# A change to a kernel

A Trainium2 kernel in Tile. Each change is traced through the code before it is run; then its result is given, and at the end why.

## The inputs

From the reference program:

~~~python
D_MODEL = 1024
BATCH = 1
SEQ = 256
DEPTH = 2
MIX_WIDTH = D_MODEL
LRU_WIDTH = MIX_WIDTH // 2
LRU_BLOCKS = 8
LRU_BLOCK_DIM = LRU_WIDTH // LRU_BLOCKS
CONV_WIDTH = 4
LRU_C = 8.0
N_HEADS = 8
HEAD_DIM = (MIX_WIDTH - LRU_WIDTH) // N_HEADS
N_KV = 2
Q_PER_KV = N_HEADS // N_KV
NSA_WIDTH = N_HEADS * HEAD_DIM
KV_WIDTH = N_KV * HEAD_DIM
N_BRANCHES = 3
CMP_BLOCK = 32
CMP_STRIDE = 16
SEL_BLOCK = 64
SEL_TOPN = 16
WINDOW = 512
Q_BLOCK = 128
FORCE_BONUS = 1e4
NEG = -1e30
PEER_HEADS = 8
PEER_KEYS = 128
PEER_TOPK = 16
PEER_KEY_DIM = 128
N_EXPERTS = PEER_KEYS * PEER_KEYS
PEER_CHUNK = 512
IN_SPLITS = (LRU_WIDTH, LRU_WIDTH, NSA_WIDTH, KV_WIDTH, KV_WIDTH, KV_WIDTH, KV_WIDTH, KV_WIDTH, KV_WIDTH, N_HEADS * N_BRANCHES)
IN_COLS = sum(IN_SPLITS)
ALPHA = (2 * DEPTH) ** 0.25
BETA = (8 * DEPTH) ** -0.25
LN_EPS = 1e-5
DEPTH_2 = 1
GRID_W = 64
CTX_LEN = 256
EPS = 1e-6
N_MOD = 6
MLA_V = 128
MLA_HEADS = D_MODEL // MLA_V
MLA_NOPE = 128
MLA_ROPE = 64
ROPE_BASE = 10000.0
def setup_inputs(seed=0):
    out = dict(first_inputs(seed))
    for name, value in second_inputs(seed + 1).items():
        if name != "x":
            out[name + "_2"] = value
    return out
def setup_inputs(seed=0):
    import zlib
    import numpy as np
    out = dict(_drawn_inputs(seed))
    spreads = {}
    factors = {'lru_ba': 8.0,
     'lru_bx': 7.646,
     'cmp_pos_k': 7.918,
     'cmpk_b1': 8.0,
     'cmpk_b2': 200.0,
     'cmpv_b1': 3.554,
     'gn_lru_g': 3.535,
     'gn_nsa_g': 3.478,
     'ctx_2': 3.578,
     'norm_mix_g_2': 8.0,
     'mla_q_norm_g_2': 8.0,
     'mla_kv_norm_g_2': 8.0,
     'hg_lb_logits_2': 4.856,
     'hg_norm_g_2': 6.984,
     'norm_ffn_g_2': 16.516,
     'b_router_2': 33.584,
     'b_gate_up_2': 64.0,
     'b_down_2': 200.0,
     'final_norm_g_2': 27.806}
    for name, (base, spread) in spreads.items():
        noise = np.random.default_rng([zlib.crc32(name.encode()), seed]).standard_normal(out[name].shape)
        drawn = base * np.exp(spread * noise) if base else spread * noise
        out[name] = jnp.asarray(drawn.astype(out[name].dtype))
    for name, factor in factors.items():
        out[name] = (out[name] * factor).astype(out[name].dtype)
    return out
~~~

## The kernel

This version passes the check below. Parts that the changes do not touch are left out, as marked.

~~~python
import math
import numpy as np
from contextlib import ExitStack
import concourse.bass as bass
import concourse.tile as tile
from concourse import mybir
FT = mybir.dt.float32
FR = mybir.dt.float32r
BF = mybir.dt.bfloat16
I32 = mybir.dt.int32
U32 = mybir.dt.uint32
AF = mybir.ActivationFunctionType
# ... lines 13 to 46 left out
def consts():
# ... lines 48 to 62 left out
    for tc in range(2):
        t = tc * 128 + p
        dd = t[:, None] - ce[None, :]
        ok = (dd >= 0) & (np.arange(16) < 15)[None, :]
        for h in range(8):
            bc[:, tc, h, :] = np.where(ok, -slopes[h] * np.abs(dd), -BIG)
# ... lines 69 to 79 left out
def const_array():
    cs = {k: np.asarray(v, np.float32) for k, v in consts().items()}
    off = 0
    for k, v in cs.items():
        CI[k] = (off, v.shape[1]); off += v.shape[1]
    return np.ascontiguousarray(np.concatenate(list(cs.values()), 1))
CONSTS = const_array()
def host_first(i):
    o = {}
    i = {k: np.asarray(v) for k, v in i.items()}
    for l in range(L):
        w, b = i["w_in"][l], i["b_in"][l]
        o[f"w1t{l}"] = cols_T(w[:, CT1])
# ... lines 93 to 107 left out
        for n in ("k", "v"):
            cw.append(i[f"cmp{n}_w1"][l].reshape(16, 128, 64).transpose(1, 0, 2).reshape(128, 1024))
# ... lines 110 to 113 left out
        o[f"wo1{l}"] = _f(np.concatenate([wo[:512], wo[512:][QPERM]], 0)).reshape(8, 128, 1024)
        o[f"wq{l}"] = cols_T(i["peer_wq"][l])
        o[f"sk{l}"] = _f(i["peer_subkeys"][l].transpose(2, 0, 1)).reshape(128, 256)
        o[f"pu{l}"] = _f(i["peer_u"][l].reshape(128, 128, 8, 128).transpose(0, 3, 2, 1)).reshape(128, 128, 1024)
        o[f"pv{l}"] = _f(i["peer_v"][l]).reshape(128, 128, 1024)
# ... lines 119 to 138 left out
def hg_masks():
# ... lines 140 to 145 left out
    m.append(s_ == t_)
    return np.ascontiguousarray(np.stack(m, 1).astype(np.float32)).reshape(128, 15 * 128)
def host_second(i):
# ... lines 149 to 151 left out
    o["w2t"] = cols_T(w[:, CT2])
# ... lines 153 to 178 left out
class Stream:
    def __init__(s, k, pool, nraw, nsp):
        s.k, s.nc = k, k.nc
        s.plan, s.loaded, s.ready, s.taken, s.tiles = [], 0, 0, 0, {}
        s.raw, s.spl = [], []
        s.buffers(pool, nraw, nsp)
    def buffers(s, pool, nraw, nsp):
        s.raw += [(pool, s.k.nm("wr")) for _ in range(nraw)]
        s.spl += [(pool, s.k.nm("ws")) for _ in range(nsp)]
    def add(s, key, ap, n=1024, eng="v", split=True):
        s.plan.append((key, ap, n, eng, split))
    def _load(s):
        key, ap, n, eng, split = s.plan[s.loaded]
        b = s.raw.pop(0)
        r = b[0].tile([128, 1024], FT, tag=b[1], bufs=1, name=s.k.nm("wr"))
        s.nc.sync.dma_start(r[:, :n], ap)
        s.tiles[s.loaded] = [r, b, None, None, None]
        s.loaded += 1
    def _split(s):
        key, ap, n, eng, split = s.plan[s.ready]
        t = s.tiles[s.ready]
        if split:
            b = t[4] = s.spl.pop(0)
            t[2], t[3] = (b[0].tile([128, 1024], FR, tag=b[1] + x, bufs=1, name=s.k.nm("w" + x)) for x in "hl")
            s.nc.scalar.activation(t[2][:, :n], t[0][:, :n], AF.Copy)
            e = s.nc.vector if eng == "v" else s.nc.gpsimd
            e.tensor_tensor(t[3][:, :n], t[0][:, :n], t[2][:, :n].bitcast(FT), OP.subtract)
            s.raw.append(t[1])
        s.ready += 1
    def pump(s):
        while True:
            if s.raw and s.loaded < len(s.plan):
                s._load()
            elif s.ready < s.loaded and (s.spl or not s.plan[s.ready][4]):
# ... lines 213 to 227 stand in the diff
        return (t[2], t[3]) if s.plan[i][4] else t[0]
class K:
    def __init__(s, ctx, tc, aps, nraw=4, nsp=3):
        s.tc, s.nc, s.aps, s.ctx = tc, tc.nc, aps, ctx
        s.cp = ctx.enter_context(tc.tile_pool(reuse_waits="tile", name="cp", bufs=1))
        s.st = ctx.enter_context(tc.tile_pool(reuse_waits="tile", name="st", bufs=1))
        s.ps = ctx.enter_context(tc.tile_pool(reuse_waits="tile", name="ps", bufs=1, space=PSUM))
        s.uid = 0
# ... lines 236 to 242 stand in the diff
        return s.ps.tile([128, 512], FT, tag="A", bufs=3, name=s.nm("A"))
    def F(s):
        return s.ps.tile([128, 512], FT, tag="F", bufs=1, name=s.nm("F"))
    def A4(s):
# ... lines 247 to 254 stand in the diff
        s.odd = s.two and not s.odd
        return s.H() if s.odd else s.ps.tile([128, 512], FT, tag="C", bufs=1, name=s.nm("C"))
    def H(s):
        return s.ps.tile([128, 512], FT, tag="H", bufs=1, name=s.nm("H"))
    def nm(s, n):
        s.uid += 1
        return f"{n}_{s.uid}"
    def split2(s, h, l, src, scale=None):
        if scale is None:
            s.nc.scalar.activation(h, src, AF.Copy)
            s.nc.vector.tensor_tensor(l, src, h.bitcast(FT), OP.subtract)
        else:
            s.nc.scalar.activation(h, src, AF.Copy, scale=scale)
            s.nc.vector.scalar_tensor_tensor(l, src, scale, h.bitcast(FT), op0=OP.mult, op1=OP.subtract)
    def mm3(s, out, a, b, first, last):
        mm = s.nc.tensor.matmul
        mm(out, a[0], b[0], start=first, stop=False)
        mm(out, a[0], b[1], start=False, stop=False)
        mm(out, a[1], b[0], start=False, stop=last)
    def proj_T(s, w, xT, out, kk=8):
        for k in range(kk):
            ks = slice(k * 128, k * 128 + 128)
            s.mm3(out, (w[0][:, ks], w[1][:, ks]), (xT[0][:, k], xT[1][:, k]), k == 0, k == kk - 1)
# ... lines 278 to 287 left out
    def to_T(s, x, xT, ts=(0, 1)):
        for t in ts:
# ... lines 290 to 310 left out
    def bcast(s, pool, ap, n, tag, bufs=1):
# ... lines 312 to 314 left out
    def prepare(s, pool):
        V, S = s.nc.vector, s.nc.scalar
        s.lru = []
        for l in range(L):
            def tl(shape, name):
                return pool.tile(shape, FT, name=f"{name}{l}")
            o = V1["ba"][0]
            vec = tl([128, 12], "lvec")
            s.nc.gpsimd.dma_start(vec, s.aps[f"vec1{l}"][:, o:o + 12])
            ba, bx, lam = (vec[:, 4 * n:4 * n + 4] for n in range(3))
            sp = tl([128, 4], "sp")
            zt = tl([128, 4], "zt")
            zw = tl([128, 4], "zw")
            S.activation(zt, lam, AF.Abs)
            S.activation(zt, zt, AF.Exp, scale=-1.0)
            V.tensor_scalar(zw, zt, 2.0, None, op0=OP.add)
            V.reciprocal(zw, zw)
            V.tensor_tensor(zw, zw, zt, OP.mult)
            V.tensor_tensor(zt, zw, zw, OP.mult)
            V.memset(sp, 2.0 / 17)
            for n in (15, 13, 11, 9, 7, 5, 3, 1):
                V.tensor_tensor(sp, sp, zt, OP.mult)
                V.tensor_scalar(sp, sp, 2.0 / n, None, op0=OP.add)
            V.tensor_tensor(sp, sp, zw, OP.mult)
            V.tensor_scalar(zt, lam, -1.0, 0.0, op0=OP.mult, op1=OP.max)
            V.tensor_tensor(sp, sp, zt, OP.add)
            V.tensor_scalar(sp, sp, -2.0, None, op0=OP.mult)
            hb = tl([128, 2, 4], "hb")
            V.tensor_scalar(hb[:, 0], ba, 0.5, None, op0=OP.mult)
            V.tensor_scalar(hb[:, 1], bx, 0.5, None, op0=OP.mult)
            s.lru.append((sp, hb))
# ... lines 346 to 352 stand in the diff
        for c in (6, 7, 8, 9, 10, 14, 11, 15, 12, 16, 13, 17):
            s.add(("w1t", l, c), a[f"w1t{l}"][c])
        for k in range(8):
            s.add(("wo1", l, k), a[f"wo1{l}"][k])
    def mixer1(s, l, x, xT, xT2):
        nc, tc, a = s.nc, s.tc, s.aps
        mm, V, S = nc.tensor.matmul, nc.vector, nc.scalar
        with tc.tile_pool(reuse_waits="tile", name=f"mx{l}", bufs=1) as sb:
            def tl(shape, name, dt=FT, bufs=1):
                return sb.tile(shape, dt, tag=name, bufs=bufs, name=s.nm(name))
            vec = tl([128, NV1], "vec")
            nc.gpsimd.dma_start(vec, a[f"vec1{l}"])
            v1 = {k: vec[:, o:o + n] for k, (o, n) in V1.items()}
            ex = ExitStack()
            eb = ex.enter_context(tc.tile_pool(reuse_waits="tile", name=f"mc{l}", bufs=1))
            def te(shape, name, bufs=1):
                return eb.tile(shape, FT, tag=name, bufs=bufs, name=s.nm(name))
            cpos = te([128, 2, 16], "cpos")
            nc.gpsimd.dma_start(cpos.rearrange("p a b -> p (a b)"), a[f"cpos{l}"])
# ... lines 372 to 383 left out
            for c in range(4):
                p = s.A()
                s.proj_T(s.take(("w1t", l, c)), xT, p[:, :256])
# ... lines 387 to 396 left out
            for n in range(2):
# ... lines 398 to 402 left out
                if n == 0:
                    p2 = s.C()
                    mm(p2[:, :32], cw2[:, 0:128], hid, start=True, stop=True)
                    V.memset(kcT, 0.0)
                    for g in range(2):
                        r = slice(64 * g, 64 * g + 64)
                        S.activation(kcT[r, g], p2[r, 16 * g:16 * g + 16], AF.Identity, bias=v1["kb2"][r])
                else:
                    hx = te([64, 2, 4, 16], "hx")
                    V.tensor_copy(hx, hid.rearrange("p (g c) -> p g c", g=2)[:, :, None, :].to_broadcast([64, 2, 4, 16]))
                    p2 = s.C()
                    mm(p2[:, :64], hx.rearrange("p a b c -> p (a b c)"), cw2[:, 128:192], start=True, stop=True)
                    vc = te([128, 64], "vc")
                    V.tensor_tensor(vc, p2[:, :64], bn[:, NN1:NN1 + 64], OP.add)
                    for j in range(4):
                        for e in range(2):
                            V.tensor_scalar(vcb[j][:, e * 64:e * 64 + 64], vc, s.c["hm"][:, j + 4 * e:j + 4 * e + 1], None, op0=OP.mult)
            ex.close()
            kT = []
            for n in range(2):
                p = s.A()
# ... lines 424 to 429 stand in the diff
                for kk in range(3 if n < 2 else 2):
                    k = 3 * n + kk
                    ws = slice(kk * NN1, kk * NN1 + NN1)
                    for t in range(2):
                        ts = slice(t * 128, t * 128 + 128)
                        s.mm3(pn[t][:, :NN1], (xT[0][:, k, ts], xT[1][:, k, ts]), (w[0][:, ws], w[1][:, ws]), k == 0, k == 7)
            vn = tl([128, 2, NN1], "vn")
            for t in range(2):
                V.tensor_tensor(vn[:, t], pn[t][:, :NN1], bn[:, :NN1], OP.add)
            gt = tl([128, 2, 24], "gt")
            S.activation(gt, vn[:, :, 256:280], AF.Tanh, scale=0.5)
            V.tensor_scalar(gt, gt, 0.5, 0.5, op0=OP.mult, op1=OP.add)
            qT = tl([128, 4, 256], "qT")
            for j in range(4):
                p = s.A()
                s.proj_T(s.take(("w1t", l, 6 + j)), xT, p[:, :256])
                V.tensor_scalar(qT[:, j], p[:, :256], bias(6 + j), 0.125, op0=OP.add, op1=OP.mult)
            pc = s.B()
# ... lines 448 to 472 left out
            yn = [tl([128, 4, 256], f"y{n}", FR) for n in range(4)]
# ... lines 474 to 476 left out
            def lru(c):
# ... lines 478 to 480 left out
                s.proj_T(s.take(("w1t", l, 10 + c)), xT, p[:, :256])
# ... lines 482 to 507 left out
                s.proj_T(s.take(("w1t", l, 14 + c)), xT, p[:, :256])
# ... lines 509 to 514 left out
            ab = ex.enter_context(tc.tile_pool(reuse_waits="tile", name=f"ma{l}", bufs=1))
            def attn(j):
                po = s.C()
                mm(po[:, :256], vcb[j], pcT, start=True, stop=False, skip_group_check=True)
                at = ab.tile([128, 4, 384], FT, tag="at", bufs=2, name=s.nm("at"))
                for b in range(2):
                    for e in range(2):
                        h = j + 4 * e
                        r = slice(64 * e, 64 * e + 64)
# ... lines 524 to 553 left out
            def fin(n, c, y):
# ... lines 555 to 557 left out
                else:
                    sq = tl([128, 256], "sq", bufs=2)
                    S.activation(sq, y, AF.Square)
                    nc.gpsimd.tensor_tensor(ysq[:, n], ysq[:, n], sq, OP.add)
                s.split2(yn[2 * n][:, c], yn[2 * n + 1][:, c], y, scale=g)
            for j in range(4):
                po = attn(j)
                fin(1, j, po[:, :256])
                lru(j)
            ex.close()
            lp = ex.enter_context(tc.tile_pool(reuse_waits="tile", name=f"ml{l}", bufs=1))
            ln_g = s.bcast(lp, a[f"rows1{l}"][0:1], D, "ln_g")
            ln_b = s.bcast(lp, a[f"rows1{l}"][1:2], D, "ln_b")
            pss = s.C()
            for n in range(2):
                for t in range(2):
                    mm(pss[:, 2 * n + t:2 * n + t + 1], ysq[:, n, t * 128:t * 128 + 128], s.c["ones"][:, 0:1], start=True, stop=True)
            V.tensor_scalar(ss, pss[:, 0:4], 1.0 / 512, LN_EPS, op0=OP.mult, op1=OP.add)
            rs = tl([128, 4], "rs")
# ... lines 577 to 589 stand in the diff
                for t in range(2):
                    for d in range(2):
                        dd = slice(d * 512, d * 512 + 512)
# ... lines 593 to 603 stand in the diff
            s.add(("pv", l, i), a[f"pv{l}"][i])
            if i + s.LEAD < 128:
                s.add(("pu", l, i + s.LEAD), a[f"pu{l}"][i + s.LEAD])
    def top16(s, vals, idx, src, scr):
        V = s.nc.vector
        V.max(vals[:, 0:8], src)
        V.max_index(idx[:, 0:8], vals[:, 0:8], src)
        V.match_replace(scr, vals[:, 0:8], src, -3e38)
        V.max(vals[:, 8:16], scr)
        V.max_index(idx[:, 8:16], vals[:, 8:16], scr)
    def peer(s, l, x, xT, xT2, after=lambda: None):
        nc, tc, a = s.nc, s.tc, s.aps
        mm, V, S, P = nc.tensor.matmul, nc.vector, nc.scalar, nc.gpsimd
        with ExitStack() as es:
            sb = es.enter_context(tc.tile_pool(reuse_waits="tile", name=f"pe{l}", bufs=1))
            dp = es.enter_context(tc.tile_pool(reuse_waits="tile", name=f"pd{l}", bufs=1, space=DRAM))
            g1 = ExitStack()
            gs = g1.enter_context(tc.tile_pool(reuse_waits="tile", name=f"pg{l}", bufs=1))
            def tl(shape, name, dt=FT, bufs=1, pool=sb):
                return pool.tile(shape, dt, tag=name, bufs=bufs, name=s.nm(name))
# ... lines 624 to 628 left out
            def phase1(i):
                w = s.take(("pu", l, i))
                p = s.B()
                s.proj_T(w, xT, p[:, :256])
                gls[i] = tl([128, 256], "gl", bufs=s.LEAD + 2)
                S.activation(gls[i], p[:, :256], AF.Gelu_apprx_tanh)
            sc = [tl([128, 16, 128], f"sc{t}", pool=gs) for t in range(2)]
            for c4 in range(4):
                qs = tl([128, 4, 256], "qs", bufs=1, pool=gs)
                for cc in range(4):
                    p = s.A()
                    s.proj_T(s.take(("wq", l, 4 * c4 + cc)), xT, p[:, :256])
# ... lines 641 to 648 left out
            for t in range(2):
                ts = slice(t * 128, t * 128 + 128)
# ... lines 651 to 698 left out
                    nc.tensor.transpose(p[:, n * 128:n * 128 + 128], src, s.ident)
                for n, dst in enumerate((eaT, ebT, gT)):
                    S.activation(dst[:, ts], p[:, n * 128:n * 128 + 128], AF.Copy)
                for b in range(8 * t, 8 * t + 8):
                    sg = tl([128, 128, 16], "sg", bufs=2, pool=gs)
                    for q in range(2):
                        t0 = b * 16 + q * 8
                        oa = tl([128, 8, 128], "oa", bufs=2, pool=gs)
                        ob = tl([128, 8, 128], "ob", bufs=2, pool=gs)
                        for o, e in ((oa, eaT), (ob, ebT)):
                            V.tensor_tensor(o, iota[:, None, :].to_broadcast([128, 8, 128]), e[:, t0:t0 + 8, None].to_broadcast([128, 8, 128]), OP.is_equal)
                        P.tensor_tensor(oa, oa, gT[:, t0:t0 + 8, None].to_broadcast([128, 8, 128]), OP.mult)
                        for r in range(2):
                            p = s.A()
                            for u in range(4):
                                mm(p[:, u * 128:u * 128 + 128], ob[:, 4 * r + u], oa[:, 4 * r + u], start=True, stop=True)
                            S.activation(sg[:, :, q * 8 + 4 * r:q * 8 + 4 * r + 4], p.rearrange("p (u e) -> p e u", u=4), AF.Copy)
                    P.dma_start(gd[b], sg)
# ... lines 717 to 738 stand in the diff
                    after()
                if i in (98, 104, 110):
                    s.step()
            sb = es.enter_context(tc.tile_pool(reuse_waits="tile", name=f"pl{l}", bufs=1))
            ln_g = s.bcast(sb, a[f"rows1{l}"][2:3], D, "ln_g")
            ln_b = s.bcast(sb, a[f"rows1{l}"][3:4], D, "ln_b")
            for t in range(2):
                for d in range(2):
                    dd = slice(d * 512, d * 512 + 512)
                    V.scalar_tensor_tensor(x[:, t, dd], x[:, t, dd], ALPHA, y[2 * t + d], op0=OP.mult, op1=OP.add)
            s.layer_norm(x, (ln_g, ln_b), sb, xT2)
    def plan_mod(s):
        w = s.aps["wmod"]
        for q in range(3):
            for k in range(8):
                for hf in range(2):
                    c0 = q * 2048 + hf * 1024
                    s.add(("wmod", q, k, hf), w[k * 128:k * 128 + 128, c0:c0 + 1024], split=False)
    def modulation(s, sb, md):
# ... lines 758 to 763 left out
        st = sb.tile([128, 8, 32], FT, name="silu32")
        V.memset(st, 0.0)
        V.tensor_copy(st[:, :, 0:2], sg.rearrange("p a b -> p b a"))
        for q in range(3):
            b = sb.tile([128, 512], FT, tag="mb", bufs=2, name=s.nm("mb"))
            P.memset(b, 0.0)
            for r in range(2):
                P.dma_start(b[r:128:32], s.aps["bmod"][:, q * 2048:q * 2048 + 2048].rearrange("o (j n) -> (o j) n", j=4))
            p = s.acc()
            for k in range(8):
                for hf in range(2):
                    w = s.take(("wmod", q, k, hf))
# ... lines 776 to 790 left out
    def rms_rows(s, sb, x, n=D, eps=EPS2):
# ... lines 792 to 831 left out
    def kv_side(s, sb, hT, key, KR, out, rope):
# ... lines 833 to 835 left out
        for c in range(2):
            p = s.acc()
            s.proj_T(s.take((key, 0 + c)), hT, p[:, :256])
# ... lines 839 to 841 left out
        s.proj_T(s.take((key, 2)), hT, p[:, :256])
# ... lines 843 to 849 left out
        ch, cl = (sb.tile([128, 2, 256], FR, tag=n, bufs=1, name=s.nm(n)) for n in ("ckh", "ckl"))
# ... lines 851 to 854 left out
        for kv in "kv":
            for n in range(2):
                w = s.take((key + kv, n))
                o = out(kv, n)
                for h2 in range(2):
                    p = s.acc()
                    for hh in range(2):
                        for k in range(2):
                            ws = slice(k * 512 + (2 * h2 + hh) * 128, k * 512 + (2 * h2 + hh) * 128 + 128)
                            s.mm3(p[:, hh * 256:hh * 256 + 256], (w[0][:, ws], w[1][:, ws]), (ch[:, k], cl[:, k]), k == 0, k == 1)
# ... lines 865 to 877 left out
    def rope(s, sb, out, p, tabs):
        V, S = s.nc.vector, s.nc.scalar
        a = sb.tile([128, 256], FT, tag="rp_a", bufs=2, name=s.nm("rpa"))
        S.activation(a, p, AF.Copy)
        q = s.C()
        s.nc.tensor.matmul(q[:, :256], tabs[2], a, start=True, stop=True)
        V.tensor_tensor(out, q[:, :256], tabs[1], OP.mult)
        V.tensor_tensor(a, a, tabs[0], OP.mult)
        V.tensor_tensor(out, out, a, OP.add)
    def nat(s, key, hT):
        pv = s.A4()
        for k in range(8):
            w = s.take((key, k))
            for t in range(2):
                for d in range(2):
                    dd = slice(d * 512, d * 512 + 512)
                    ts = slice(t * 128, t * 128 + 128)
                    s.mm3(pv[2 * t + d], (hT[0][:, k, ts], hT[1][:, k, ts]), (w[0][:, dd], w[1][:, dd]), k == 0, k == 7)
        return pv
# ... lines 897 to 903 stand in the diff
    def plan_nat(s, key, n):
        for k in range(8):
            s.add((key, k), s.aps["w2n"][n, k])
    def plan_cv(s):
        for c in range(8):
            s.add(("cv", c), s.aps["w2v"][c])
    def plan_cf(s, d):
        for c in range(8):
            s.add(("cf", d, c), s.aps["w2t"][17 + 8 * d + c])
    def plan_block2(s):
        a = s.aps
        s.plan_kv("lk")
        for c in range(6):
            s.add(("lq", c), a["w2t"][3 + c])
        for c in range(12):
            s.add(("wqb", c), a["wqb"][c], 768)
        s.plan_nat("lgm", 2)
        s.plan_nat("lv", 0)
        s.plan_nat("lg", 1)
        s.plan_nat("lgh", 3)
        for g in range(2):
            for n, o in (("lqh", 9), ("lff", 17), ("lfb", 25)):
                for c in range(4):
                    s.add((n, 4 * g + c), a["w2t"][o + 4 * g + c])
# ... lines 928 to 935 left out
    def load_vec2(s, pool):
        V, S = s.nc.vector, s.nc.scalar
        v = pool.tile([128, NV2], FT, name="vec2")
        s.nc.gpsimd.dma_start(v, s.aps["vec2"])
# ... lines 940 to 948 left out
    def context_kv(s, sb, dr):
        nc, a = s.nc, s.aps
        V, S, P = nc.vector, nc.scalar, nc.gpsimd
        hT = [sb.tile([128, 8, 256], FR, name=f"chT{i}") for i in range(2)]
        gs = sb.tile([128, 8], FT, name="gs")
        V.scalar_tensor_tensor(gs, s.modT[:, 1, 8:16], 1.0, s.vec2["nmg"], op0=OP.add, op1=OP.mult)
        with s.tc.tile_pool(reuse_waits="tile", name="cx0", bufs=1) as s0:
# ... lines 956 to 961 left out
        with s.tc.tile_pool(reuse_waits="tile", name="cx1", bufs=1) as s1:
# ... lines 963 to 971 left out
    def context_state(s, sb, dr, dirs, hT=None):
        nc, a = s.nc, s.aps
        mm, V, S, P = nc.tensor.matmul, nc.vector, nc.scalar, nc.gpsimd
        def tl(shape, name, dt=FT, bufs=1):
            return sb.tile(shape, dt, tag=name, bufs=bufs, name=s.nm(name))
        v = tl([128, 2, 1024], "cvn")
        if hT:
            for h in range(4):
                p = s.acc()
                for hh in range(2):
                    s.proj_T(s.take(("cv", 2 * h + hh)), hT, p[:, hh * 256:hh * 256 + 256])
# ... lines 983 to 985 left out
        else:
            hT = [tl([128, 8, 256], f"chT{i}", FR) for i in range(2)]
# ... lines 988 to 992 left out
        for d in dirs:
            for c in range(8):
                p = s.acc()
                s.proj_T(s.take(("cf", d, c)), hT, p[:, :256])
# ... lines 997 to 1019 left out
    def scratch(s, ctx):
        dp = ctx.enter_context(s.tc.tile_pool(reuse_waits="tile", name="dr", bufs=1, space=DRAM))
        dr = {n: dp.tile(sh, dt, name="d_" + n) for n, sh, dt in (
            ("md", [1, 6144], FT), ("k", [128, 8, 256], FT), ("kr", [128, 256], FT), ("v", [128, 2, 1024], FT), ("cv", [128, 2048], FT))}
        dr["h"] = [dp.tile([128, 2048], FR, name=f"d_h{i}") for i in range(2)]
        dr["st"] = [dp.tile([128, 1024], FT, name=f"d_st{i}") for i in range(2)]
        return dr
    def background(s, name, nraw, nsp, plan, body):
        def run():
            with s.tc.tile_pool(reuse_waits="tile", name=name, bufs=1) as sb:
# ... lines 1030 to 1044 left out
    def mixer2(s, x, dr):
        nc, tc, a = s.nc, s.tc, s.aps
# ... lines 1047 to 1049 left out
        sp = outer.enter_context(tc.tile_pool(reuse_waits="tile", name="m2p", bufs=1))
# ... lines 1051 to 1053 left out
        st = [sp.tile([128, 8, 128], FT, name=f"st{d}") for d in range(2)]
# ... lines 1055 to 1062 left out
        es = ExitStack()
        hp = es.enter_context(tc.tile_pool(reuse_waits="tile", name="m2h", bufs=1))
        hT = [hp.tile([128, 8, 256], FR, name=f"lhT{i}") for i in range(2)]
        gs = hp.tile([128, 8], FT, name="gs2")
        V.scalar_tensor_tensor(gs, modT[:, 0, 8:16], 1.0, s.vec2["nmg"], op0=OP.add, op1=OP.mult)
        with tc.tile_pool(reuse_waits="tile", name="m2x", bufs=1) as s0:
# ... lines 1069 to 1072 left out
        with tc.tile_pool(reuse_waits="tile", name="m2m", bufs=1) as sb:
# ... lines 1074 to 1078 left out
            with tc.tile_pool(reuse_waits="tile", name="m2q", bufs=1) as s1:
                s.fin = lambda *_: None
                for _ in s.kv_side(s1, hT, "lk", KR[:, 0:256], lambda kv, n: K[:, 4 * n:4 * n + 4, 0:256] if kv == "k" else Vt[:, 0:2, 512 * n:512 * n + 512], tabs):
                    pass
                cT = s1.tile([128, 6, 256], FT, name="cq")
                for c in range(6):
                    p = s.A()
                    s.proj_T(s.take(("lq", c)), hT, p[:, :256])
# ... lines 1087 to 1089 left out
                ch, cl = (s1.tile([128, 6, 256], FR, name=n) for n in ("cqh", "cql"))
# ... lines 1091 to 1093 left out
                for c in range(12):
                    p = s.A()
                    s.proj_T(s.take(("wqb", c)), (ch, cl), p[:, :256], kk=6)
# ... lines 1097 to 1100 left out
            pv = s.nat("lgm", hT)
            for t in range(2):
                for d in range(2):
                    sig(Ym[:, t, d * 512:d * 512 + 512], pv[2 * t + d])
            scale = 192.0 ** -0.5
            for g in range(2):
                for t in range(2):
                    ts = slice(t * 128, t * 128 + 128)
                    po = s.C()
                    zz = sb.tile([128, 4], FT, tag="zz2", bufs=2, name=s.nm("zz"))
                    for hh in range(4):
                        h = 4 * g + hh
                        r = slice(64 * (h % 2), 64 * (h % 2) + 64)
                        p = s.B()
                        mm(p, qT[:, h, ts], K[:, h], start=True, stop=False)
                        mm(p, qR[r, h // 2, ts], KR[r], start=False, stop=True)
# ... lines 1117 to 1133 left out
        vp = es.enter_context(tc.tile_pool(reuse_waits="tile", name="m2v", bufs=1))
        Wg = vp.tile([128, 2, 1024], FT, name="Wg")
        vn = vp.tile([128, 2, 1024], FT, name="vn2")
        pv = s.nat("lv", hT)
        for t in range(2):
            for d in range(2):
                S.activation(vn[:, t, d * 512:d * 512 + 512], pv[2 * t + d], AF.Copy)
        pv = s.nat("lg", hT)
        for t in range(2):
            for d in range(2):
                w = Wg[:, t, d * 512:d * 512 + 512]
                sig(w, pv[2 * t + d])
                V.tensor_tensor(w, w, pv[2 * t + d], OP.mult)
                wv = w.rearrange("p (h v) -> p h v", h=4)
                V.tensor_tensor(wv, wv, hg[:, None, :].to_broadcast([128, 4, 128]), OP.mult)
        pv = s.nat("lgh", hT)
        with tc.tile_pool(reuse_waits="tile", name="m2s", bufs=1) as sb:
            for t in range(2):
                for d in range(2):
                    w = Wg[:, t, d * 512:d * 512 + 512]
                    sg = sb.tile([128, 512], FT, tag="sgh", bufs=2, name=s.nm("sgh"))
                    sig(sg, pv[2 * t + d])
                    V.tensor_tensor(w, w, sg, OP.mult)
        with tc.tile_pool(reuse_waits="tile", name="m2g", bufs=1) as sb:
            msk = sb.tile([128, 15, 128], mybir.dt.uint8, name="msk")
            nc.gpsimd.dma_start(msk.rearrange("p a b -> p (a b)"), a["hmask"])
            for g in range(2):
                def tl(shape, name, dt=FT, bufs=1):
                    return sb.tile(shape, dt, tag=name, bufs=bufs, name=s.nm(name))
# ... lines 1163 to 1166 left out
                for c in range(4):
                    p = s.A()
                    s.proj_T(s.take(("lqh", 4 * g + c)), hT, p[:, :256])
                    sig(q[:, c], p[:, :256])
                    V.scalar_tensor_tensor(q[:, c], q[:, c], 128.0 ** -0.5, p[:, :256], op0=OP.mult, op1=OP.mult)
                for d in range(2):
                    for c in range(4):
                        p = s.A()
                        s.proj_T(s.take(("lff" if d == 0 else "lfb", 4 * g + c)), hT, p[:, :256])
# ... lines 1176 to 1181 left out
                for hh in range(4):
                    p = s.B()
                    for c in range(2):
                        cs = slice(c * 128, c * 128 + 128)
                        mm(p[:, cs], ksum[:, hh, cs], q[:, hh, cs], start=True, stop=True)
                    for c in range(2):
                        V.copy_predicated(att[:, hh, c, c], msk[:, 14], p[:, c * 128:c * 128 + 128])
                for lv in range(8):
                    m = 1 << lv
                    for hh in range(4):
                        p = s.B()
                        if m < 128:
                            for d in range(2):
                                for c in range(2):
                                    cs = slice(c * 128, c * 128 + 128)
                                    mm(p[:, (2 * d + c) * 128:][:, :128], KW[d][:, hh, cs], QE[d][:, hh, cs], start=True, stop=True)
# ... lines 1198 to 1215 left out
                for t in range(2):
                    ts = slice(t * 128, t * 128 + 128)
                    po = s.C()
                    for hh in range(4):
# ... lines 1220 to 1223 left out
                        for d in range(2):
                            mm(o, QE[d][:, hh, ts], st[d][:, h], start=False, stop=d == 1)
# ... lines 1226 to 1237 left out
        es.close()
        with tc.tile_pool(reuse_waits="tile", name="m2o", bufs=1) as sb:
            yT = [sb.tile([128, 8, 256], FR, name=f"yT{i}") for i in range(2)]
            s.to_T(Ym, yT)
            pw = s.A4()
            for k in range(8):
                w = s.take(("wo2", k))
                for t in range(2):
                    ts = slice(t * 128, t * 128 + 128)
                    for d in range(2):
                        dd = slice(d * 512, d * 512 + 512)
                        s.mm3(pw[2 * t + d], (yT[0][:, k, ts], yT[1][:, k, ts]), (w[0][:, dd], w[1][:, dd]), k == 0, k == 7)
            for t in range(2):
                for d in range(2):
                    dd = slice(d * 512, d * 512 + 512)
                    tmp = sb.tile([128, 512], FT, tag="mo_t", bufs=2, name=s.nm("mot"))
                    V.tensor_tensor(tmp, pw[2 * t + d], row2[:, dd], OP.mult)
                    V.tensor_tensor(x[:, t, dd], x[:, t, dd], tmp, OP.add)
# ... lines 1256 to 1259 left out
    def plan_moe(s):
        a = s.aps
        n = 0
        for e in range(s.NE + 1):
            for part in range(3):
                if e == s.NE and part != 1 or e == 0 and part == 1:
                    continue
                for k in range(8):
                    src = a["wdn"][e - 1, k] if part == 1 else a["wgu"][e, part // 2, k]
                    s.add(("mo", e, part, k), src, eng="p" if n % s.POOL_EVERY == 3 else "v")
                    n += 1
    def moe(s, x, md):
        nc, tc, a = s.nc, s.tc, s.aps
        mm, V, S, P = nc.tensor.matmul, nc.vector, nc.scalar, nc.gpsimd
        iota = s.c["iota"]
        es = ExitStack()
        sp = es.enter_context(tc.tile_pool(reuse_waits="tile", name="mo", bufs=1))
        s.w.buffers(sp, 1, 1)
        Y = sp.tile([128, 2, 1024], FT, name="moY")
        hN = [sp.tile([128, 2, 1024], FR, name=f"hN{i}") for i in range(2)]
        posm = sp.tile([128, 2, 32], FT, name="posm")
        Pm = sp.tile([128, 2, 32], FT, name="Pm")
        posT = sp.tile([32, 256], FR, name="posT")
        most = sp.tile([1, 1], I32, name="most")
        PT = sp.tile([64, 256], FR, name="PTm")
        ids = sp.tile([64, 32], FR, name="ids")
        S.activation(ids, s.c["ids"][:64], AF.Copy)
        bgu = sp.tile([64, 2048], FR, name="bgu")
        bdn = sp.tile([64, 1024], FR, name="bdn")
        with tc.tile_pool(reuse_waits="tile", name="mo0", bufs=1) as sb:
            for src, dst, n in (("bgu", bgu, 2048), ("bdn", bdn, 1024)):
                b = sb.tile([64, n], FT, name=src + "r")
                h = sb.tile([64, n], FR, name=src + "h")
# ... lines 1293 to 1370 left out
            ph = sb.tile([64, 256], FR, name="PTh")
# ... lines 1372 to 1374 left out
        with tc.tile_pool(reuse_waits="tile", name="mo1", bufs=1) as sb, tc.manual_schedule():
            def tl(shape, name, dt=FT, bufs=1):
                return sb.tile(shape, dt, tag=name, bufs=bufs, name=s.nm(name))
# ... lines 1378 to 1380 left out
            X, O, OT, pw, aT, y, gu, dn = {}, {}, {}, {}, {}, {}, {}, {}
            hold = []
            def onehots(e2):
                O[e2] = tl([128, 2, 2, 128], "O", FR, 2)
# ... lines 1385 to 1387 left out
            def gather(e2, j):
                p = s.B()
                for b in range(2):
                    ks = slice((2 * j + b) * 128, (2 * j + b) * 128 + 128)
                    for n in range(4):
                        mm(p[:, b * 256:b * 256 + 256], hN[n // 2][:, n % 2, ks], O[e2][:, n % 2].rearrange(flat), start=n == 0, stop=n == 3)
                X[e2, j] = [tl([128, 2, 256], f"X{i}{j}", FR) for i in range(2)]
                s.split2(X[e2, j][0].rearrange(flat), X[e2, j][1].rearrange(flat), p)
            def places(e):
# ... lines 1397 to 1399 left out
                OT[e] = tl([128, 256], "OT", FR, s.GRP + 1)
                V.tensor_scalar(OT[e], p[:, 0:256], s.c["pcol"], None, op0=OP.is_equal)
                pw[e], scr = tl([128, 1], "pw", bufs=3), tl([128, 256], "pws")
                V.scalar_tensor_tensor(scr, OT[e].bitcast(FT), 1.0, p[:, 256:512], op0=OP.mult, op1=OP.mult, accum_out=pw[e])
            def swiglu(e, hf):
                pg, pl = gu.pop((e, hf))
# ... lines 1406 to 1412 left out
            def turn(e, hf, gl):
                if hf == 0:
                    aT[e] = [tl([128, 8, 128], f"aT{i}", FR, 2) for i in range(2)]
# ... lines 1416 to 1419 left out
            def take_y(e, d):
                if d == 0:
                    y[e] = [tl([128, 1024], f"ye{i}", FR, s.GRP + 1) for i in range(2)]
                dd = slice(d * 512, d * 512 + 512)
                s.split2(y[e][0][:, dd], y[e][1][:, dd], dn[e][d], scale=pw[e])
            def combine(e, q):
                t, d = divmod(q, 2)
                dd = slice(d * 512, d * 512 + 512)
                p = s.B()
                es_ = range(e - s.GRP + 1, e + 1)
                for n in es_:
                    for i in range(2):
                        mm(p, OT[n][:, t * 128:t * 128 + 128], y[n][i][:, dd], start=n == es_[0] and i == 0, stop=n == e and i == 1)
                if e < s.GRP:
                    V.tensor_copy(Y[:, t, dd], p)
                else:
                    V.tensor_tensor(Y[:, t, dd], Y[:, t, dd], p, OP.add)
# ... lines 1437 to 1440 left out
            for e in range(s.NE + 1):
                for part in range(3):
                    if e == s.NE and part != 1 or e == 0 and part == 1:
                        continue
                    for k in range(8):
                        w = s.take(("mo", e, part, k))
                        if part == 1:
# ... lines 1448 to 1452 left out
                            for d in range(2):
                                dd = slice(d * 512, d * 512 + 512)
                                s.mm3(dn[n][d], (aT[n][0][:, k], aT[n][1][:, k]), (w[0][:, dd], w[1][:, dd]), False, k == 7)
                        else:
# ... lines 1457 to 1462 left out
                            for i in range(2):
                                ws = slice(i * 512, i * 512 + 512)
                                s.mm3(gu[e, hf][i], (x_[0][:, k % 2, o:o + 128], x_[1][:, k % 2, o:o + 128]), (w[0][:, ws], w[1][:, ws]), False, k == 7)
                        if part == 0:
# ... lines 1467 to 1470 left out
                            if k == 4 and e:
                                turn(e - 1, 1, act.pop((e - 1, 1)))
                            if k == 7 and e == 0:
                                act[e, 0] = swiglu(e, 0)
                        if part == 1:
                            if k == 0 and e < s.NE:
                                act[e, 0] = swiglu(e, 0)
                            if k == 5 and e < s.NE:
                                turn(e, 0, act.pop((e, 0)))
                        if part == 2:
                            if e == 0 and k == 4:
                                turn(e, 0, act.pop((e, 0)))
# ... lines 1483 to 1491 left out
                if e == s.NE - 1:
                    act[e, 1] = swiglu(e, 1)
                    turn(e, 1, act.pop((e, 1)))
# ... lines 1495 to 1501 left out
        with tc.tile_pool(reuse_waits="tile", name="mo2", bufs=1) as sb:
# ... lines 1503 to 1510 left out
        es.close()
    def moe_rest(s, posm, Pm, hN, Y):
        nc, tc, a = s.nc, s.tc, s.aps
        mm, V, S, P = nc.tensor.matmul, nc.vector, nc.scalar, nc.gpsimd
        iota = s.c["iota"]
        with tc.tile_pool(reuse_waits="tile", name="mr", bufs=1) as sb:
            def tl(shape, name, dt=FT, bufs=1):
                return sb.tile(shape, dt, tag=name, bufs=bufs, name=s.nm(name))
            with tc.For_i(0, s.NE, 1) as i:
# ... lines 1520 to 1524 left out
                pp, scr = tl([128, 2, 2], "pp"), tl([128, 32], "scr")
                O, Of = tl([128, 2, 128], "O", FR), tl([128, 2, 128], "Of")
                for t in range(2):
                    V.scalar_tensor_tensor(scr, posm[:, t], -128.0, se, op0=OP.add, op1=OP.mult, accum_out=pp[:, t, 0:1])
                    V.scalar_tensor_tensor(scr, Pm[:, t], 1.0, se, op0=OP.mult, op1=OP.mult, accum_out=pp[:, t, 1:2])
                    V.tensor_scalar(Of[:, t], iota, pp[:, t, 0:1], None, op0=OP.is_equal)
                    V.tensor_copy(O[:, t], Of[:, t])
                X = tl([128, 8, 128], "X")
# ... lines 1533 to 1537 left out
                p, OT, pw = s.C(), tl([128, 256], "OT"), tl([128, 1], "pw")
# ... lines 1539 to 1542 left out
                for t in range(2):
                    mm(p[:, 0:1], Of[:, t], pp[:, t, 1:2], start=t == 0, stop=t == 1)
                V.tensor_copy(pw, p[:, 0:1])
# ... lines 1546 to 1570 left out
                        mm(q[n], aT[:, k], w[:, n * 512:n * 512 + 512], start=k == 0, stop=k == 7)
                y = tl([128, 1024], "y")
                for n in range(2):
                    dd = slice(n * 512, n * 512 + 512)
                    V.tensor_tensor(y[:, dd], q[n], bd[:, dd], OP.add)
                V.tensor_scalar(y, y, pw, None, op0=OP.mult)
                for t in range(2):
                    for n in range(2):
                        dd = slice(n * 512, n * 512 + 512)
                        p = s.B()
                        mm(p, OT[:, t * 128:t * 128 + 128], y[:, dd], start=True, stop=True)
                        V.tensor_tensor(Y[:, t, dd], Y[:, t, dd], p, OP.add)
def build(tc, aps, out):
    nc = tc.nc
    with ExitStack() as ctx:
        s = K(ctx, tc, aps)
        for l in range(L):
            s.plan_mixer1(l)
            s.plan_peer(l)
# ... lines 1590 to 1596 stand in the diff
            hT = yield from s.context_kv(sb, dr)
            with tc.tile_pool(reuse_waits="tile", name="cx2", bufs=1) as sb:
                yield from s.context_state(sb, dr, [0], hT)
        s.two = False
        with tc.tile_pool(reuse_waits="tile", name="b1", bufs=1) as bp:
            s.background("f0", 4, 0, s.plan_mod, lambda sb: s.modulation(sb, dr["md"]))
            s.rate = 2
            def new():
# ... lines 1605 to 1611 stand in the diff
                s.finish()
                xT = new() if l == 0 else None
                if l == 0:
                    s.peer(l, x, xT2, xT, lambda: s.background("f1", 2, 2, lambda: (s.plan_kv("ck"), s.plan_cv(), s.plan_cf(0)), fill1))
                    s.rate = 1
                else:
                    s.peer(l, x, xT2, xT, lambda: s.background("f2", 2, 2, lambda: s.plan_cf(1), lambda sb: s.context_state(sb, dr, [1])))
        s.finish()
        s.two = True
        s.mixer2(x, dr)
        s.moe(x, dr["md"])
        nc.sync.dma_start(out.rearrange("(t p) d -> p t d", p=128), x)
def kernel(**inputs):
    import concourse.bacc as bacc
    from concourse.bass_utils import run_bass_kernel_spmd
    arrays = {"consts": CONSTS, "x": _f(inputs["x"]).reshape(T, D)}
    arrays.update(host_first(inputs))
    arrays.update(host_second(inputs))
    nc = bacc.Bacc("TRN2", target_bir_lowering=False, num_devices=1)
    arrays = {f"in_{n}": a for n, a in arrays.items()}
    aps = {n[3:]: nc.dram_tensor(n, a.shape, mybir.dt.from_np(a.dtype), kind="ExternalInput").ap() for n, a in arrays.items()}
    out = nc.dram_tensor("out", (T, D), FT, kind="ExternalOutput").ap()
    with tile.TileContext(nc) as tc:
        build(tc, aps, out)
    r = run_bass_kernel_spmd(nc, [arrays], core_ids=[0])
    return r.results[0]["out"].reshape(1, T, D)
~~~

## The check

Each version is built for the chip and then run in the instruction-level simulator with its race detector on. The run must end, and the outputs must be finite and agree with the reference within bounds. A version can fail by a data race, a semaphore race, a deadlock, NaN or inf, wrong values, a read of memory that it has not written, or a refusal by the build. The simulator fills memory that was never written with NaN and refuses most reads of bytes that still belong to an earlier tile. Tile gives a tile its slot at its first write; tiles of one tag take their slots in the order in which the code first writes them, while other ready work may be reordered; a deadlock over slots is found when the kernel is built. The race detector takes semaphore waits and drains, with what follows from them, as order. Queue order serves between TensorE's matmuls and transposes, except in the row-tile case below; on another engine it does not order a compute instruction's write after an earlier compute instruction's read, whatever the distance. It also counts as data races, when nothing orders them, two engines on one PSUM bank and 32-partition quadrant, reads included; two matmuls from different row tiles of one tiling mode into one bank and quadrant; and two Pool instructions in which different Q7 cores both read or both write the same 16 partitions, the cores being counted from each operand's start partition. A wait on an engine's compute instruction covers its earlier compute instructions. Most reads of SBUF or PSUM bytes last written under another tensor's name are refused, padding included.

## Change 1, to the kernel above

~~~diff
--- before.py
+++ after.py
@@ -213,15 +213,17 @@
                 s._split()
             else:
                 return
-    def take(s, key):
+    def take(s, key, hold=False):
         i = s.taken
         assert s.plan[i][0] == key, (s.plan[i][0], key)
-        if i:
-            t = s.tiles.pop(i - 1)
-            if t[4]:
-                s.spl.append(t[4])
-            else:
-                s.raw.append(t[1])
+        if not hold:
+            for j in sorted(s.tiles):
+                if j < i:
+                    t = s.tiles.pop(j)
+                    if t[4]:
+                        s.spl.append(t[4])
+                    else:
+                        s.raw.append(t[1])
         s.pump()
         s.taken += 1
         t = s.tiles[i]
@@ -236,7 +238,8 @@
         s.w = s.main = Stream(s, s.st, nraw, nsp)
         s.acc, s.tp, s.two, s.odd, s.bg = s.A, s.B, True, False, None
         c = s.cp.tile([128, CONSTS.shape[1]], FT, name="consts")
-        s.nc.sync.dma_start(c, aps["consts"])
+        s.nc.sync.dma_start(c[:, :128], aps["consts"][:, :128])
+        s.late = lambda: s.nc.sync.dma_start(c[:, 128:], aps["consts"][:, 128:])
         s.c = {k: c[:, o:o + n] for k, (o, n) in CI.items()}
         s.ident = s.c["ident"]
     def A(s):
@@ -247,8 +250,8 @@
         return [s.A(), s.A(), s.A(), s.F()]
     def add(s, *a, **k):
         s.w.add(*a, **k)
-    def take(s, key):
-        return s.w.take(key)
+    def take(s, key, hold=False):
+        return s.w.take(key, hold)
     def B(s):
         return s.ps.tile([128, 512], FT, tag="B", bufs=2, name=s.nm("B"))
     def C(s):
@@ -346,7 +349,7 @@
     def plan_mixer1(s, l):
         a = s.aps
         for c in range(6):
-            s.add(("w1t", l, c), a[f"w1t{l}"][c])
+            s.add(("w1t", l, c), a[f"w1t{l}"][c], eng="p" if l and c < 3 else "v")
         for n in range(3):
             m = 3 * NN1 if n < 2 else 2 * NN1
             s.add(("w1n", l, n), a[f"w1n{l}"][:, n * 3 * NN1:n * 3 * NN1 + m], m)
@@ -424,6 +427,8 @@
                 s.proj_T(s.take(("w1t", l, 4 + n)), xT, p[:, :256])
                 kT.append(tl([128, 256], f"kT{n}"))
                 S.activation(kT[n], p[:, :256], AF.Identity, bias=bias(4 + n))
+            if l == 0:
+                s.prepare(sb)
             pn = [s.A(), s.A()]
             for n in range(3):
                 w = s.take(("w1n", l, n))
@@ -577,13 +582,14 @@
             s.rsqrt(rs, ss, 4, sb)
             for n in range(2):
                 pw = [s.A(), s.A(), s.A(), s.C()]
-                for c in range(4):
-                    w = s.take(("wo1", l, 4 * n + c))
+                for cs in ((0,), (1,), (2,), (3,)) if n == 0 else ((0,), (1, 2, 3)):
+                    ws = [s.take(("wo1", l, 4 * n + c), c != cs[0]) for c in cs]
                     for t in range(2):
                         ts = slice(t * 128, t * 128 + 128)
-                        for d in range(2):
-                            dd = slice(d * 512, d * 512 + 512)
-                            s.mm3(pw[2 * t + d], (yn[2 * n][:, c, ts], yn[2 * n + 1][:, c, ts]), (w[0][:, dd], w[1][:, dd]), c == 0, c == 3)
+                        for c, w in zip(cs, ws):
+                            for d in range(2):
+                                dd = slice(d * 512, d * 512 + 512)
+                                s.mm3(pw[2 * t + d], (yn[2 * n][:, c, ts], yn[2 * n + 1][:, c, ts]), (w[0][:, dd], w[1][:, dd]), c == 0, c == 3)
                 if n == 0:
                     for t in range(2):
                         V.tensor_scalar(x[:, t], x[:, t], ALPHA, None, op0=OP.mult)
@@ -593,11 +599,11 @@
                         V.scalar_tensor_tensor(x[:, t, dd], pw[2 * t + d], rs[:, 2 * n + t:2 * n + t + 1], x[:, t, dd], op0=OP.mult, op1=OP.add)
             s.layer_norm(x, (ln_g, ln_b), lp, xT2)
             ex.close()
-    LEAD = 40
+    LEAD = 38
     def plan_peer(s, l):
         a = s.aps
         for c in range(16):
-            s.add(("wq", l, c), a[f"wq{l}"][c])
+            s.add(("wq", l, c), a[f"wq{l}"][c], eng="p" if c < 3 else "v")
         for i in range(s.LEAD):
             s.add(("pu", l, i), a[f"pu{l}"][i], eng="v" if i >= 20 else "p")
         for i in range(128):
@@ -717,22 +723,28 @@
                 for i in range(t * s.LEAD // 2, (t + 1) * s.LEAD // 2):
                     phase1(i)
             g1.close()
+            pp = es.enter_context(tc.tile_pool(reuse_waits="tile", name=f"pp{l}", bufs=1))
             y = [s.A(), s.A(), s.A(), s.C()]
+            last = []
             for i in range(128):
                 if i % 8 == 0:
-                    g = tl([128, 16, 8, 16], "g", bufs=2)
+                    g = tl([128, 16, 8, 16], "g", bufs=2, pool=pp)
                     P.dma_start(g.rearrange("p b e t -> p b (e t)"), bass.AP(tensor=gd[0].tensor, offset=gd[0].offset + i * 16,
                                                                           ap=[[128 * 16, 128], [128 * 128 * 16, 16], [1, 128]]))
                 gl = gls.pop(i)
-                ah, al = tl([128, 256], "ah", FR, bufs=2), tl([128, 256], "al", FR, bufs=2)
+                ah, al = tl([128, 256], "ah", FR, bufs=3, pool=pp), tl([128, 256], "al", FR, bufs=3, pool=pp)
                 V.tensor_tensor(gl.rearrange("p (b t) -> p b t", b=16), gl.rearrange("p (b t) -> p b t", b=16), g[:, :, i % 8], OP.mult)
                 s.split2(ah, al, gl)
-                w = s.take(("pv", l, i))
+                last.append((i, ah, al, s.take(("pv", l, i), i > 125)))
+                if i in (125, 126):
+                    continue
                 for t in range(2):
                     ts = slice(t * 128, t * 128 + 128)
-                    for d in range(2):
-                        dd = slice(d * 512, d * 512 + 512)
-                        s.mm3(y[2 * t + d], (ah[:, ts], al[:, ts]), (w[0][:, dd], w[1][:, dd]), i == 0, i == 127)
+                    for n, ah, al, w in last:
+                        for d in range(2):
+                            dd = slice(d * 512, d * 512 + 512)
+                            s.mm3(y[2 * t + d], (ah[:, ts], al[:, ts]), (w[0][:, dd], w[1][:, dd]), n == 0, n == 127)
+                last = []
                 if i + s.LEAD < 128:
                     phase1(i + s.LEAD)
                 if i == 96:
@@ -897,7 +909,7 @@
     def plan_kv(s, key, eng="v"):
         a = s.aps
         for c in range(3):
-            s.add((key, c), a["w2t"][c], eng=eng)
+            s.add((key, c), a["w2t"][c], eng="p" if key == "lk" else eng)
         for kv in "kv":
             for n in range(2):
                 s.add((key + kv, n), a["wk" + kv][n], eng=eng)
@@ -1590,7 +1602,9 @@
         s.plan_block2()
         s.plan_moe()
         x = s.cp.tile([128, 2, D], FT, name="x")
-        nc.sync.dma_start(x, aps["x"].rearrange("(t p) d -> p t d", p=128))
+        for t in range(2):
+            nc.sync.dma_start(x[:, t], aps["x"][128 * t:128 * t + 128])
+        s.late()
         s.load_vec2(s.cp)
         dr = s.scratch(ctx)
         def fill1(sb):
@@ -1605,7 +1619,6 @@
                 return [bp.tile([128, 8, 256], FR, tag=f"xT{i}", name=s.nm("xT")) for i in range(2)]
             xT = new()
             s.to_T(x, xT)
-            s.prepare(bp)
             for l in range(L):
                 xT2 = new()
                 s.mixer1(l, x, xT, xT2)
~~~

### Trace

1. The hunks, in order.
 - `take` gains `hold`; without it, every index below `i` is released (`spl`/`raw` lists).
 - The consts DMA is cut at column 128; the rest goes into `s.late`.
 - `K.take` forwards `hold`.
 - `plan_mixer1`, `plan_peer` and `plan_kv` set `eng="p"` for some low halves.
 - `mixer1` gains `if l == 0: s.prepare(sb)`, placed after the `kT` loop.
 - The `wo1` loop groups c 1, 2, 3 when `n == 1`.
 - `LEAD` goes from 40 to 38.
 - `peer` moves `g`, `ah`, `al` to a new pool `pp{l}`, with `ah`/`al` at 3 buffers, and merges i = 125, 126, 127.
 - `x` is loaded in two DMAs, followed by `s.late()`.
 - `s.prepare(bp)` is removed from `build`.

2. `take` with `hold`. In `wo1`, n = 1: c = 0 is taken alone. The take of c = 1 has `c != cs[0]` False, so it releases c = 0 and pumps. The takes of 2 and 3 hold. Live split pairs are 1, 2, 3, which is `nsp=3`. Is there a slot for 3? c = 0's slot returned at the take of c = 1, and its matmuls were already emitted, so the split of 3 waits only on earlier work. `raw` entries return in `_split`. The next ordinary take (`("wq", l, 0)` in `peer`) meets `for j in sorted(s.tiles): if j < i` and releases all three. The count closes at exactly three.

3. The tail of `peer`. i = 124 runs alone with `last = [(124, ...)]`, then `last = []`. i = 125: `i > 125` is False, so 124 is released, 127 can be split, and `continue` follows. i = 126 and 127 hold. At 127 `last` has three entries, with three `ah` and three `al` buffers live against `bufs=3`. The loop rebinds `ah, al, w`, but `ah` and `al` are assigned afresh on the next trip, and `w` is read only inside that loop. Besides the matmuls and `last = []`, what `continue` skips is `phase1` (needs i + 38 < 128), `after()` at 96 and `s.step()` at 98, 104, 110, none of these three at 125 or 126. No deadlock here.

4. Accumulation groups. In `wo1`, `start` is `c == 0` and `stop` is `c == 3`. For each bank `pw[2*t+d]` the order stays c = 0, 1, 2, 3. In `peer`, n runs 0 to 127 in order for each `y` bank, with `start` at n == 0 only. The four tiles are separate PSUM tiles, so no `first_mm` clears a neighbour's bits; the Trainium skill's PSUM page limits the clear to one bank and the written quadrants. Values are unchanged.

5. `LEAD` 38. `phase1` runs 19 per t, so 38 in all. `gl` has `LEAD + 2` = 40 buffers. In the main loop `phase1(i + 38)` runs for i < 90, reaching 127. The plan adds pu 0..37, then pv i followed by pu i + 38 while below 128, which is the order of the takes. It agrees.

6. `eng="p"`: the subtract becomes `gpsimd.tensor_tensor` on `t[0]` and `t[2]`, both SBUF, already used for pu below 20. GpSimd is allowed SBUF operands. Closed.

7. Consts. Who reads columns from 128 on before `s.late()`? The lines of `K.__init__` only make views. `plan_*` only append to `s.plan`. `s.late()` stands before `load_vec2`, `modulation` and `to_T`. The two column ranges together cover the tile. The `x` DMAs write `[128, 1024]` each, and both halves are written. Closed.

8. `prepare`. The removed call was `s.prepare(bp)`, and `bp` lives until both layers finish. The new call is `s.prepare(sb)` where `sb` is `with tc.tile_pool(reuse_waits="tile", name=f"mx{l}", bufs=1) as sb` for l = 0. Inside, `for l in range(L)` makes `sp0, hb0, sp1, hb1` and others from that pool, and `s.lru.append((sp, hb))` stores both layers. `build` has `for l in range(L)` with an `else` branch for l other than 0, and `DEPTH = 2`, so two layers run.

9. Does layer 1 get its own values? The guard `if l == 0` stops a second `prepare`, so in `mixer1(1)` the list still holds tiles of `mx0`. The lines of `lru` that read `s.lru` are left out, but the list is built per layer and nothing printed reads it elsewhere, so the recurrence of layer 1 must use entry 1. The `mx0` pool closed at the end of `mixer1(0)`. Layer 0 is fine: `prepare` comes before `lru(j)` inside the same pool.

10. What lies between? `s.peer(0, ...)` opens `pe0` and `pg0` above the same base, with `sc` (2 × 8 KiB), `qs`, `sg` (2 × 8 KiB), `oa`, `ob` and 40 `gl` tiles of 1 KiB. Those pools take the space that `mx0` gave back, so `sp1` and `hb1` are overlaid unless by chance left alone. Then `mx1` also opens there.

11. How does that show? A tile's release in Tile depends on all its accessors. The accessors of `sp1` and `hb1` include instructions of `mixer1(1)`, which need `xT` of layer 1, which `peer(0)` writes at its end through `layer_norm(x, ..., xT2)`. The tiles of `peer(0)` that fall on those bytes must wait for the release at their first write. So `peer(0)` waits for a release that waits for layer 1, and layer 1 waits for `peer(0)`: a cycle, found when the kernel is built. If instead the close of `mx0` ends the tile regardless of later readers, layer 1 reads bytes last written under a peer tile's name, which the simulator refuses. A refusal at the late access itself is a third way. Printed lines do not settle between them.

12. Weighing. The slot counts, banks, plan order and const split all close. The one fault is the lifetime of the layer 1 `sp`/`hb` tiles, met on every schedule. By the release rule the slot cycle at the build comes before any simulated read, so a deadlock is the first forecast, with a stale read next.

Verdict before the run: it deadlocks (chance of passing: 4 in 100).

### Result

The version deadlocked.

~~~text
DeadlockException: Deadlock detected!
Tile wr_406_2148 (needed by I-2149, InstDMACopy from kernel.py::194) is waiting for a slot of tag 'wr_4' of pool 'st' (bufs=1); all of that tag's slots are held by wr_387_2007.
Tile wh_404_2144 (needed by I-2146, InstActivation from kernel.py::203) is waiting for a slot of tag 'ws_7h' of pool 'st' (bufs=1); all of that tag's slots are held by wh_389_2035.
Tile wr_410_2180 (needed by I-2181, InstDMACopy from kernel.py::194) is waiting for a slot of tag 'wr_1' of pool 'st' (bufs=1); all of that tag's slots are held by wr_391_2039.
Tile A_396_2098 (needed by I-2105, InstMatmult from kernel.py::274) is waiting for a slot of tag 'A' of pool 'ps' (bufs=3); all of that tag's slots are held by A_378_1990, A_388_2034, A_392_2066.
Tile wh_408_2176 (needed by I-2178, InstActivation from kernel.py::203) is waiting for a slot of tag 'ws_5h' of pool 'st' (bufs=1); all of that tag's slots are held by wh_393_2067.
Tile wr_414_2212 (needed by I-2213, InstDMACopy from kernel.py::194) is waiting for a slot of tag 'wr_2' of pool 'st' (bufs=1); all of that tag's slots are held by wr_395_2071.
Tile wh_412_2208 (needed by I-2210, InstActivation from kernel.py::203) is waiting for a slot of tag 'ws_6h' of pool 'st' (bufs=1); all of that tag's slots are held by wh_397_2099.
Tile wr_418_2244 (needed by I-2245, InstDMACopy from kernel.py::194) is waiting for a slot of tag 'wr_3' of pool 'st' (bufs=1); all of that tag's slots are held by wr_399_2103.
If the tiles on a line above must be live at the same time, raise bufs= for their tag or give some of them another tag.
  line 1647, in kernel: with tile.TileContext(nc) as tc:
~~~

## Trying a fix

Steps 9 to 11 found it: `sp1` and `hb1` belong to `mx0`. The message's `A_378`, `A_388` and `A_392` are the first three `wq` accumulators of `peer(0)`; `A_396` is the fourth. Their copies into `qs` likely wait for those bytes, so the `ws_` and `wr_` slots stay held.

~~~diff
--- before.py
+++ after.py
@@ -358,5 +358,5 @@
         for k in range(8):
             s.add(("wo1", l, k), a[f"wo1{l}"][k])
-    def mixer1(s, l, x, xT, xT2):
+    def mixer1(s, l, x, xT, xT2, keep):
         nc, tc, a = s.nc, s.tc, s.aps
         mm, V, S = nc.tensor.matmul, nc.vector, nc.scalar
@@ -429,5 +429,5 @@
                 S.activation(kT[n], p[:, :256], AF.Identity, bias=bias(4 + n))
             if l == 0:
-                s.prepare(sb)
+                s.prepare(keep)
             pn = [s.A(), s.A()]
             for n in range(3):
@@ -1622,5 +1622,5 @@
             for l in range(L):
                 xT2 = new()
-                s.mixer1(l, x, xT, xT2)
+                s.mixer1(l, x, xT, xT2, bp)
                 s.finish()
                 xT = new() if l == 0 else None
~~~

The tiles of `prepare` live in `bp` again, which outlasts both layers, while the call keeps its new place after the `kT` loop. `peer(0)` then waits for no reader in layer 1. `bp` already held these tiles in the passing kernel, so the space total should not grow on their account. The remaining risk is a fault that the deadlock hid, in the held weight slots, the `pp` pool or the reordered work. Chance of passing: 87 in 100.

The patched version passed the check.

The run confirms that with `prepare`'s tiles in `bp` the build ends and the values agree; it was not run on a chip. The patch cures the fault, keeps the call's new place, and gives up only the tiles' move into `mx0`. That `A_378` and its fellows stay held because their copies into `qs` wait for those bytes is a guess at left-out lines and at addresses that are not printed. The other hunks passed together, so none is proven alone. No other printed place shows the same slip.

## Why change 1 failed

Tile's release of a tile depends on all its accessors, so a tile read after its pool closes ties the next user of that space to the read. The rule comes from Tile's release step. `s.lru.append((sp, hb))` keeps layer 1's pair past the pool; its reader in `mixer1(1)` stands in left-out lines. That reader comes after `peer(0)`, whose tiles on those bytes wait for the release, which closes the cycle. Before the change, `s.prepare(bp)` put both pairs in `b1`, open over both layers.

On a chip. The build stops while the instructions are being ordered, so no program exists and nothing reaches a chip.

The trace in hindsight. Steps 8 to 11 decided it, and they hold.

Step 9 rested on left-out lines for layer 1's read of `s.lru`, and step 10 took the overlay of `sp1` and `hb1` as likely without addresses. Step 11 left three outcomes open; the result settles on the slot cycle at the build. The patched version still holds the other hunks of the change and passes, which supports steps 2 to 7 without testing any hunk alone.

To carry over. When a setup call that makes tiles for several layers moves into another pool, check that this pool stays open until the last layer's read; a stored tile that outlives its pool can tie the next user of the space to a later reader.
